# A change to a kernel

A Trainium2 kernel in raw Bass. Each change is traced through the code before it is run; then its result is given, and at the end why.

## The inputs

From the reference program:

~~~python
D_MODEL = 1024
BATCH = 1
SEQ = 256
DEPTH = 1
N_HEADS = 8
HEAD_DIM = 64
ATTN_WIDTH = N_HEADS * HEAD_DIM
ATTN_SCALE = HEAD_DIM ** -0.5
IDX_HEADS = 8
IDX_DIM = 64
IDX_SCALE = (IDX_HEADS ** -0.5) * (IDX_DIM ** -0.5)
TOPK_MAX = 256
Q_BLOCK = 128
CONV_CH = 512
CONV_WIDTH = 31
N_BRANCH = 2
N_BUCKETS = 32
MAX_DISTANCE = 128
N_EXPERTS = 32
TOP_K_EXPERTS = 4
D_EXPERT = 1024
SWIGLU_LIMIT = 7.0
SWIGLU_ALPHA = 1.702
PLE_DIM = 256
LN_EPS = 1e-5
DEEPNORM_ALPHA = (2 * DEPTH) ** 0.25
DEEPNORM_BETA = (8 * DEPTH) ** -0.25
IN_SPLITS = [ATTN_WIDTH, ATTN_WIDTH, ATTN_WIDTH, IDX_HEADS * IDX_DIM, IDX_DIM, IDX_HEADS,
             2 * CONV_CH, D_MODEL, D_MODEL]
IN_COLS = sum(IN_SPLITS)
kernel_name = "hybrid_dsa_conformer_moe_block"
_drawn_inputs = setup_inputs
def setup_inputs(seed: int = 0) -> dict:
    key = jax.random.key(seed)
    ks = jax.random.split(key, 26)
    f32 = jnp.float32
    def nrm(k, shape, fan_in, scale=1.0):
        return jax.random.normal(k, shape, f32) * (scale * fan_in ** -0.5)
    def small(k, shape, s=0.02):
        return jax.random.normal(k, shape, f32) * s
    L = DEPTH
    return {
        "x": jax.random.normal(ks[0], (BATCH, SEQ, D_MODEL), f32),
        "p": jax.random.normal(ks[1], (DEPTH, BATCH, SEQ, PLE_DIM), f32),
        "w_in": nrm(ks[2], (L, D_MODEL, IN_COLS), D_MODEL),
        "b_in": small(ks[3], (L, IN_COLS)),
        "w_o_attn": nrm(ks[4], (L, ATTN_WIDTH, D_MODEL), ATTN_WIDTH),
        "w_dw": nrm(ks[5], (L, CONV_WIDTH, CONV_CH), CONV_WIDTH),
        "b_dw": small(ks[6], (L, CONV_CH)),
        "conv_ln_g": 1.0 + small(ks[7], (L, CONV_CH)),
        "conv_ln_b": small(ks[8], (L, CONV_CH)),
        "w_o_conv": nrm(ks[9], (L, CONV_CH, D_MODEL), CONV_CH),
        "w_out": nrm(ks[10], (L, D_MODEL, D_MODEL), D_MODEL, DEEPNORM_BETA),
        "ln1_g": 1.0 + small(ks[11], (L, D_MODEL)),
        "ln1_b": small(ks[12], (L, D_MODEL)),
        "w_router": nrm(ks[13], (L, D_MODEL, N_EXPERTS), D_MODEL),
        "b_router": small(ks[14], (L, N_EXPERTS), 0.01),
        "w_gate_up": nrm(ks[15], (L, N_EXPERTS, D_MODEL, 2 * D_EXPERT), D_MODEL),
        "b_gate_up": small(ks[16], (L, N_EXPERTS, 2 * D_EXPERT)),
        "w_down": nrm(ks[17], (L, N_EXPERTS, D_EXPERT, D_MODEL), D_EXPERT, DEEPNORM_BETA),
        "b_down": small(ks[18], (L, N_EXPERTS, D_MODEL)),
        "w_ple_gate": nrm(ks[19], (L, D_MODEL, D_MODEL), D_MODEL),
        "w_ple_proj": nrm(ks[20], (L, PLE_DIM, D_MODEL), PLE_DIM, DEEPNORM_BETA),
        "ln2_g": 1.0 + small(ks[21], (L, D_MODEL)),
        "ln2_b": small(ks[22], (L, D_MODEL)),
        "rel_bias": small(ks[23], (N_BUCKETS, N_HEADS), 0.5),
    }
def setup_inputs(seed=0):
    import zlib
    import numpy as np
    out = dict(_drawn_inputs(seed))
    spreads = {}
    factors = {'b_dw': 3.281,
     'conv_ln_g': 4.217,
     'conv_ln_b': 4.547,
     'b_router': 3.382,
     'b_gate_up': 8.0,
     'b_down': 6.627,
     'ln2_g': 2.748,
     'ln2_b': 2.828}
    for name, (base, spread) in spreads.items():
        noise = np.random.default_rng([zlib.crc32(name.encode()), seed]).standard_normal(out[name].shape)
        drawn = base * np.exp(spread * noise) if base else spread * noise
        out[name] = __import__('jax').numpy.asarray(drawn.astype(out[name].dtype))
    for name, factor in factors.items():
        out[name] = (out[name] * factor).astype(out[name].dtype)
    return out
~~~

## The kernel

This version passes the check below. Parts that the changes do not touch are left out, as marked.

~~~python
import concourse.bass as bass
from concourse import mybir
from contextlib import ExitStack
import math
import numpy as np
D, S, P = 1024, 256, 128
NT = S // P
KD = D // P
H, HD = 8, 64
TOPK = min(256, S // 4)
IDX_SCALE = (8 ** -0.5) * (64 ** -0.5)
CW, CC = 31, 512
NB = 32
NE, TOPE = 32, 4
PD = 256
CAP = 64
LIMIT, SW_ALPHA = 7.0, 1.702
EPS = 1e-5
ALPHA = 2 ** 0.25
NEG = -1.0e30
BELOW = -3.0e38
TAKEN = -3.4e38
Q0, K0, V0, QI0 = 0, 512, 1024, 1536
KI0, WI0, CA0, CG0, GA0, GC0, IN_COLS = 2048, 2112, 2120, 2632, 3144, 4168, 5192
NS = 12
SLOT = 2048
CW256 = 256
FRONT = ([("in", QI0, 256), ("in", QI0 + 256, 256), ("in", KI0, 72)]
# ... lines 29 to 33 left out
NF = len(FRONT)
CPE = 12
NCHUNK = NF + NE * CPE
TILES = ["qi"] * 4 + ["q"] * 4 + ["k"] * 4 + ["a", "a", "g", "g"] * 2 + ["ga"] * 8 + ["gc"] * 8
def rel_bucket_onehot():
    dist = (S - 1) - np.arange(S + P)
    d = np.maximum(dist, 1).astype(np.float32)
    large = 16 + (np.log(d / np.float32(16)) / np.float32(math.log(128 / 16)) * np.float32(16)).astype(np.int32)
    bucket = np.where(dist < 16, dist, np.minimum(large, NB - 1))
    return ((bucket[None, :] == np.arange(NB)[:, None]) & (dist >= 0)[None, :]).astype(np.float32)
BANK_ORDER = (0, 2, 1, 3)
class Tally:
    def __init__(self, start=0):
        self.n = start
    def up(self, k=1):
        self.n += k
        return self.n
def program(nc, x, xT, pT, w_in, bT, bki, b_in, w_oa, w_oc, w_out, dwT, convT, ln1g, ln1b, w_r, b_r,
            w_gu, bguT, w_dn, b_dn, w_pg, w_pp, ln2g, ln2b, relb, onehot, out, table, counts_dram):
    F32, I32, U32 = mybir.dt.float32, mybir.dt.int32, mybir.dt.uint32
    ALU, ACT, AX = mybir.AluOpType, mybir.ActivationFunctionType, mybir.AxisListType
    ctx = ExitStack()
    with ctx:
        def sb(name, shape, dt=F32):
            return ctx.enter_context(nc.sbuf_tensor(name, shape, dt))
        def sem(name):
            return ctx.enter_context(nc.semaphore(name))
        ring = sb("ring", [P, NS, SLOT])
        arena = sb("arena", [P, 27400])
        bank = [ctx.enter_context(nc.psum_tensor(f"bank{i}", [P, 512], F32)) for i in range(8)]
        def view(at, n):
            return arena[:, at:at + n]
# ... lines 66 to 75 left out
        U = CW - 1 + S
# ... lines 77 to 95 left out
        XT = view(o, 1024).rearrange("p (k q c) -> p k q c", k=KD, q=2)
        hsb = view(o + 1024, 2048)
        gt = view(o + 3072, 512).rearrange("p (f c) -> p f c", f=8)
        up = view(o + 3584, 512).rearrange("p (f c) -> p f c", f=8)
        sg = view(o + 4096, 512).rearrange("p (f c) -> p f c", f=8)
        act_sb = view(o + 4608, 512).rearrange("p (f c) -> p f c", f=8)
        ysb = view(o + 5120, 1024)
        G2 = view(o + 6144, 512).rearrange("p (q t) -> p q t", q=2)
        sel = view(o + 6656, 256).rearrange("p (t q c) -> p t q c", t=NT, q=2)
# ... lines 105 to 107 left out
        ident, flip, upper, ones = (view(o + P * j, P) for j in range(4))
        o += 512
        iota_c = view(o, CAP)
        iota_e = view(o + 64, NE)
# ... lines 112 to 126 left out
        NEP = NE + 2
        mask = view(o + 392, NT * NEP).rearrange("p (t e) -> p t e", t=NT)
        gate = view(o + 460, NT * NEP).rearrange("p (t e) -> p t e", t=NT)
        slot1 = view(o + 528, NT * NEP).rearrange("p (t e) -> p t e", t=NT)
        rl = view(o + 596, NT * NE).rearrange("p (t e) -> p t e", t=NT)
        br = view(o + 660, NE)
        bgu = view(o + 692, NE * 16).rearrange("p (e f) -> p e f", e=NE)
        selg = view(o + 1204, 512).rearrange("p (q t h c) -> p q t h c", q=2, t=NT, h=2)
        assert o + 1716 <= 27400
        relb_sb = sb("relb_sb", [NB, H])
        oneh_sb = sb("oneh_sb", [NB, S + P])
        tab_sb = sb("tab_sb", [H, S + P])
        wr_sb = sb("wr_sb", [P, KD, NE])
        idxu = sb("idxu", [P, NT, 8], U32)
        cnt_i = sb("cnt_i", [P, NE], I32)
        bd_sb = view(15736, 1024)[0:NE, :]
        gT_sb = view(16760, 256)[0:NE, :]
        pT_sb = view(17016, 512).rearrange("p (k t) -> p k t", k=2)
        wpp_sb = view(6144, 2048).rearrange("p (k d) -> p k d", k=2)
        vb = view(13688, 512)
        arrived = [sem(f"slot{i}_arrived") for i in range(NS)]
        chunk_used = sem("chunk_used")
        small_in = sem("small_in")
# ... lines 150 to 174 left out
        var1, std1, x1_ready = sem("var1"), sem("std1"), sem("x1_ready")
        xt_done, x1T_out = sem("x1T_done"), sem("x1T_out")
        rl_done, rl_shift, rl_exp = sem("rl_done"), sem("rl_shift"), sem("rl_exp")
        mask_ready, cum_done, cnt_ready, cnt_out = sem("mask_ready"), sem("cum_done"), sem("cnt_ready"), sem("cnt_out")
        selg_ready, selg_part, sel_ready = sem("selg_ready"), sem("selg_part"), sem("sel_ready")
        gath_done, xt_half, xt_ready = sem("gath_done"), sem("xt_half"), sem("xt_ready")
        gT_done, gT_out, bias_done, acc_out = sem("gT_done"), sem("gT_out"), sem("bias_done"), sem("acc_out")
        sgt_done, g2_out, gu_done, h_out = sem("sgt_done"), sem("g2_out"), sem("gu_done"), sem("h_out")
        comb_done, t_done, t_read = sem("comb_done"), sem("t_done"), sem("t_read")
        sw_biased, sw_summed, sw_prod = sem("sw_biased"), sem("sw_summed"), sem("sw_prod")
        sig_in, sig_out, act_ready = sem("sig_in"), sem("sig_out"), sem("act_ready")
        d_done, y_half, y_sb_out = sem("d_done"), sem("y_half"), sem("y_sb_out")
# ... lines 187 to 189 left out
        def wslot(i):
            return ring[:, i % NS, :]
# ... lines 192 to 213 left out
        def expert_used(e, c):
            if c == KD - 1:
                return gu_done, e * 4 + 4
            if c == CPE - 1:
                return d_done, e + 1
            return chunk_used, e * (CPE - 2) + (c + 1 if c < KD else c)
        def expert_slot(c):
            w = wslot(NF + c)
            return w if c < KD else w.rearrange("p (k d) -> p k d", k=2)
        with nc.Block() as block:
            @block.sync
            def _(sp):
                sp.dma_start(xT_sb, xT.rearrange("(k p) t -> p k t", p=P)).then_inc(xT_in, 16)
                for i, (what, c0, n) in enumerate(FRONT):
                    if i >= NS:
                        sp.wait_ge(*front_used(i - NS))
                    sp.dma_start(w_view(i), src[what][:, c0:c0 + n].rearrange("(k p) c -> p k c", p=P)
                                 ).then_inc(arrived[i % NS], 16)
                for c in range(CPE):
                    i = NF + c
                    sp.wait_ge(*front_used(i - NS))
                    sp.dma_start(expert_slot(c), expert_chunk(0, c)).then_inc(arrived[i % NS], 16)
            @block.gpsimd
            def _(g):
                n = Tally()
                g.memset(ident, 0.0).then_inc(pool_chain, 1)
                g.memset(flip, 0.0).then_inc(pool_chain, 1)
                g.memset(upper, 1.0).then_inc(pool_chain, 1)
                g.memset(u_sb[:, :, 0:CW - 1], 0.0).then_inc(consts, 1)
                g.memset(ones, 1.0).then_inc(consts, 1)
                g.memset(epsc, EPS).then_inc(consts, 1)
                g.memset(mask[:, :, :], 0.0).then_inc(consts, 1)
                g.memset(gate[:, :, :], 0.0).then_inc(consts, 1)
                g.memset(slot1[:, :, :], 0.0).then_inc(consts, 1)
                g.iota(iota_c, [[1, CAP]], base=1, channel_multiplier=0,
                       allow_small_or_imprecise_dtypes=True).then_inc(consts, 1)
                g.iota(iota_e, [[1, NE]], base=0, channel_multiplier=0,
                       allow_small_or_imprecise_dtypes=True).then_inc(consts, 1)
                g.wait_ge(pool_chain, 3)
                g.affine_select(out=ident, in_=ident, compare_op=ALU.not_equal, fill=1.0, base=0,
                                pattern=[[-1, P]], channel_multiplier=1).then_inc(consts, 1)
                g.affine_select(out=flip, in_=flip, compare_op=ALU.not_equal, fill=1.0, base=-(P - 1),
                                pattern=[[1, P]], channel_multiplier=1).then_inc(consts, 1)
                g.affine_select(out=upper, in_=upper, compare_op=ALU.is_gt, fill=0.0, base=0,
                                pattern=[[1, P]], channel_multiplier=-1).then_inc(consts, 1)
                g.wait_ge(relu_used, 2 * H)
                g.affine_select(out=score[:, 0:P], in_=score[:, 0:P], compare_op=ALU.is_ge, fill=BELOW,
                                base=0, pattern=[[-1, P]], channel_multiplier=1).then_inc(score_masked, 1)
                g.affine_select(out=score[:, P:3 * P], in_=score[:, P:3 * P], compare_op=ALU.is_ge, fill=BELOW,
                                base=P, pattern=[[-1, S]], channel_multiplier=1).then_inc(score_masked, 1)
                g.wait_ge(chosen, 1)
                g.affine_select(out=amask[:, 0:P], in_=amask[:, 0:P], compare_op=ALU.is_ge, fill=NEG,
                                base=0, pattern=[[-1, P]], channel_multiplier=1).then_inc(amask_ready, 1)
                g.affine_select(out=amask[:, P:3 * P], in_=amask[:, P:3 * P], compare_op=ALU.is_ge, fill=NEG,
                                base=P, pattern=[[-1, S]], channel_multiplier=1).then_inc(amask_ready, 1)
            @block.tensor
            def _(pe):
# ... lines 271 to 415 left out
                mm.then_inc(rl_done, 1)
                pe.wait_ge(mask_ready, 2)
                pe.matmul(bank[5][:, 0:NE], upper, mask[:, 0, 0:NE], start=True, stop=True)
                pe.matmul(bank[5][:, NE:2 * NE], upper, mask[:, 1, 0:NE], start=True, stop=False)
                pe.matmul(bank[5][:, NE:2 * NE], ones, mask[:, 0, 0:NE], start=False, stop=True)
                pe.matmul(bank[5][:, 2 * NE:3 * NE], ones, mask[:, 0, 0:NE], start=True, stop=False)
                pe.matmul(bank[5][:, 2 * NE:3 * NE], ones, mask[:, 1, 0:NE], start=False, stop=True).then_inc(cum_done, 1)
            @block.scalar
            def _(a):
                a.dma_start(relb_sb[:, :], relb).then_inc(relb_in, 16)
                a.dma_start(oneh_sb[:, :], onehot).then_inc(relb_in, 16)
                a.dma_start(bT_sb, bT).then_inc(small_in, 16)
                a.dma_start(bki_sb, bki).then_inc(small_in, 16)
                a.dma_start(bwi, b_in[WI0:WI0 + 8].partition_broadcast(P)).then_inc(small_in, 16)
                a.dma_start(vb, b_in[V0:V0 + 512].partition_broadcast(P)).then_inc(small_in, 16)
                a.dma_start(dw, dwT.rearrange("p (a j) -> p a j", a=4)).then_inc(small_in, 16)
                a.dma_start(cv, convT.rearrange("p (j a) -> p j a", j=3)).then_inc(small_in, 16)
                a.dma_start(wr_sb[:, :, :], w_r.rearrange("(k p) e -> p k e", p=P)).then_inc(small_in, 16)
                a.dma_start(br, b_r.partition_broadcast(P)).then_inc(small_in, 16)
                a.dma_start(bgu, bguT.rearrange("p (e f) -> p e f", e=NE)).then_inc(small_in, 16)
                a.dma_start(x_sb, x.rearrange("(t p) d -> p t d", p=P)).then_inc(x_in, 16)
                a.wait_ge(tab_done, 1)
                a.activation(tab_sb[:, :], bank[7][0:H, 0:S + P], ACT.Identity).then_inc(tab_ready, 1)
                a.wait_ge(tab_ready, 1)
                a.dma_start(table, tab_sb[:, :]).then_inc(tab_out, 16)
                a.wait_ge(tab_out, 16)
                skew = bass.AP(tensor=table.tensor, offset=0, ap=[[1, P], [S + P, H], [1, S]])
                a.dma_start(hankel, skew).then_inc(hankel_in, 16)
                a.wait_ge(small_in, 16 * 9)
                cnt = Tally()
                def evac(dst, func, bias, scale=1.0):
                    n = cnt.n
                    a.wait_ge(tile_done, n + 1)
                    a.activation(dst, bank[n % 4][:, 0:S], func, bias=bias, scale=scale).then_inc(tile_out, 1)
                    cnt.up()
                for j in range(4):
# ... lines 452 to 521 left out
                            i.then_inc(a_chain, 1)
                a.wait_ge(rl_shift, 2)
                a.activation(rl[:, :, :], rl[:, :, :], ACT.Exp).then_inc(rl_exp, 1)
                a.wait_ge(cnt_ready, 1)
                a.dma_start(counts_dram, cnt_i[0:1, :]).then_inc(cnt_out, 16)
                a.wait_ge(cnt_out, 16)
            @block.vector
            def _(v):
                c = Tally()
                v.wait_ge(small_in, 16 * 9)
                nc.vector.tensor_scalar(bq, bT_sb[:, 4:8], 0.125, None, ALU.mult).then_inc(bq_ready, 1)
                v.wait_ge(wi_done, 2)
                nc.vector.tensor_tensor(wsc, bank[7][:, 0:16].rearrange("p (t h) -> p t h", t=NT),
                                        bwi.unsqueeze(1).to_broadcast([P, NT, 8]), ALU.add).then_inc(v_chain, 1)
                v.wait_ge(v_chain, c.up())
                nc.vector.tensor_scalar(wsc, wsc, IDX_SCALE, None, ALU.mult).then_inc(wi_out, 1)
# ... lines 538 to 689 left out
                c.up()
                v.wait_ge(cum_done, 1)
                for t in range(NT):
                    nc.vector.scalar_tensor_tensor(slot1[:, t, 0:NE], bank[5][:, t * NE:(t + 1) * NE], 1.0,
                                                   mask[:, t, 0:NE], ALU.add, ALU.mult).then_inc(v_chain, 1)
                    c.up()
                nc.vector.tensor_copy(cnt_i[:, :], bank[5][:, 2 * NE:3 * NE]).then_inc(cnt_ready, 1)
        def gather(pe, experts):
            for k in range(KD):
                for t in range(NT):
                    mm = pe.matmul(bank[4 + k // 4][:, (k % 4) * P:(k % 4 + 1) * P], x1[:, t, k * P:(k + 1) * P],
                                   sel[:, t, :, :], start=(t == 0), stop=(t == NT - 1))
            return mm
        def gate_up(pe, w, k, q, done=None):
# ... lines 704 to 710 left out
        def turn(pe, hh):
            for g in range(2):
                for f in range(4):
                    at = g * 1024 + (4 * hh + f) * P
                    mm = pe.transpose(bank[4 + 2 * hh + g][:, f * P:(f + 1) * P], hsb[:, at:at + P], ident)
            return mm
        def down(pe, w, f, kk):
            a = (f % 2) * CAP
            for n in range(2):
                mm = pe.matmul(bank[6 + n][a:a + CAP, :], act_sb[:, f, :], w[:, kk * 1024 + n * 512:kk * 1024 + (n + 1) * 512],
                               start=(f < 2), stop=(f >= 6))
            return mm
        def combine(pe, q, j):
            return pe.matmul(bank[4 + j % 2][:, :], G2[:, q, (j // 2) * P:(j // 2 + 1) * P],
                             ysb[:, (j % 2) * 512:(j % 2) * 512 + 512], start=True, stop=True)
        def acc_part(j):
            return acc[:, j // 2, (j % 2) * 512:(j % 2) * 512 + 512]
        def halves(b):
            return bank[b][:, :].rearrange("p (f h c) -> p f h c", f=4, h=2)
        def swiglu(v, e, hh, n):
# ... lines 731 to 747 left out
            v.wait_ge(sw_prod, n)
            v.wait_ge(sig_out, n)
            nc.vector.tensor_tensor(act_sb[:, fs, :], up[:, fs, :], sg[:, fs, :], ALU.mult).then_inc(act_ready, 1)
        def bgu_of(e, g, hh):
            at = g * 8 + 4 * hh
            return bgu[:, bass.ds(e, 1), at:at + 4].rearrange("p e f -> p (e f)").unsqueeze(2)
        with nc.Block() as block:
            @block.sync
            def _(sp):
                def load(e, c):
                    sp.wait_ge(*expert_used(e - 1, c))
                    if c < KD:
                        w = w_gu[bass.ds(e, 1), c * P:(c + 1) * P, :]
                        w = w.rearrange("e p d -> (e p) d")
                        dst = wslot(NF + c)
                    else:
                        w = w_dn[bass.ds(e, 1), (c - KD) * 256:(c - KD + 1) * 256, :]
                        w = w.rearrange("e (k p) d -> (e p) k d", p=P)
                        dst = wslot(NF + c).rearrange("p (k d) -> p k d", k=2)
                    sp.dma_start(dst, w).then_inc(arrived[(NF + c) % NS], 16)
                with sp.Fori(1, NE) as e:
                    for c in range(CPE):
                        load(e, c)
                for j in range(4):
                    i = NCHUNK + j
                    sp.wait_ge(*expert_used(NE - 1, j))
                    sp.dma_start(wslot(i).rearrange("p (k c) -> p k c", k=KD),
                                 w_pg[:, j * 256:(j + 1) * 256].rearrange("(k p) c -> p k c", p=P)
                                 ).then_inc(arrived[i % NS], 16)
            @block.gpsimd
            def _(g):
                g.memset(ysb, 0.0).then_inc(y_sb_out, 1)
                g.memset(G2[:, 1, :], 0.0).then_inc(g2_out, 1)
            @block.tensor
            def _(pe):
                pe.wait_ge(selg_ready, 1)
                gather(pe, 0).then_inc(gath_done, 1)
                for t in range(NT):
                    mm = pe.transpose(bank[6][0:NE, t * P:(t + 1) * P], gate[:, t, 0:NE], ident)
                mm.then_inc(gT_done, 1)
# ... lines 788 to 793 left out
                with pe.Fori(0, NE // 2) as i:
                    for q in range(2):
# ... lines 796 to 815 left out
                        for hh in range(2):
                            pe.wait_ge(h_out, e * 4 + (2 + 2 * hh))
                            if hh == 0:
                                pe.wait_ge(acc_out, e * 4 + 8)
                            turn(pe, hh).then_inc(t_done, 1)
                        if q == 1:
                            pe.wait_ge(selg_ready, i + 2)
                            pe.wait_ge(t_read, e * 2 + 1)
                            gather(pe, 0).then_inc(gath_done, 1)
                        pe.wait_ge(t_read, e * 2 + 2)
                        for f in range(8):
                            ch = NF + KD + f // 2
                            if f % 4 == 0:
                                pe.wait_ge(act_ready, e * 2 + (f // 4 + 1))
                            if f % 2 == 0:
                                pe.wait_ge(arrived[ch % NS], e * 16 + 16 * (ch // NS + 1))
# ... lines 832 to 841 left out
            def _(a):
                a.dma_start(lng, ln2g.partition_broadcast(P)).then_inc(ln_in, 16)
                a.dma_start(lnb, ln2b.partition_broadcast(P)).then_inc(ln_in, 16)
                def xt_out(n):
                    a.wait_ge(gath_done, n)
                    for b in range(2):
                        a.activation(XT[:, 4 * b:4 * b + 4, :, :],
                                     bank[4 + b][:, :].rearrange("p (k q c) -> p k q c", k=4, q=2),
                                     ACT.Identity).then_inc(xt_half if b == 0 else xt_ready, 1)
                xt_out(1)
                a.wait_ge(gT_done, 1)
                a.activation(gT_sb, bank[6][0:NE, 0:S], ACT.Identity).then_inc(gT_out, 1)
                with a.Fori(0, NE // 2) as i:
                    for q in range(2):
                        e = i * 2 + q
                        a.wait_ge(sgt_done, e + 1)
                        a.activation(G2[:, q, :], bank[4][:, 0:S], ACT.Identity).then_inc(g2_out, 1)
                        for n, b in enumerate(BANK_ORDER):
                            a.wait_ge(gu_done, e * 4 + (n + 1))
                            a.activation(hsb[:, b * 512:(b + 1) * 512], bank[b][:, :], ACT.Identity).then_inc(h_out, 1)
                        for hh in range(2):
                            a.wait_ge(sig_in, e * 2 + (hh + 1))
                            a.activation(sg[:, 4 * hh:4 * hh + 4, :], gt[:, 4 * hh:4 * hh + 4, :], ACT.Sigmoid,
                                         scale=SW_ALPHA).then_inc(sig_out, 1)
                        if q == 1:
                            xt_out(i + 2)
                        a.wait_ge(d_done, e + 1)
                        for n in range(2):
                            a.activation(ysb[:, n * 512:(n + 1) * 512], bank[6 + n][:, :], ACT.Identity
                                         ).then_inc(y_half if n == 0 else y_sb_out, 1)
            @block.vector
            def _(v):
                def select(first, n0):
                    nc.vector.tensor_tensor(sel[:, :, :, :],
                                            iota_c.unsqueeze(1).unsqueeze(1).to_broadcast([P, NT, 2, CAP]),
                                            slot1[:, :, bass.ds(first, 2)].unsqueeze(3).to_broadcast([P, NT, 2, CAP]),
                                            ALU.is_equal).then_inc(sel_ready, 1)
                    v.wait_ge(sel_ready, n0)
                    for q in range(2):
                        for t in range(NT):
                            nc.vector.tensor_tensor(
                                selg[:, q, t, :, :], sel[:, t, q:q + 1, :].to_broadcast([P, 2, CAP]),
                                gate[:, t, bass.ds(first + q, 1)].unsqueeze(2).to_broadcast([P, 2, CAP]),
                                ALU.mult).then_inc(selg_ready if (q, t) == (1, 1) else selg_part, 1)
                select(0, 1)
                for j in range(4):
                    v.wait_ge(bias_done, j + 1)
                    nc.vector.scalar_tensor_tensor(acc_part(j), x1[:, j // 2, (j % 2) * 512:(j % 2) * 512 + 512], ALPHA,
                                                   bank[j][:, :], ALU.mult, ALU.add).then_inc(acc_out, 1)
                with v.Fori(0, NE // 2) as i:
                    for q in range(2):
                        e = i * 2 + q
                        if q == 1:
                            v.wait_ge(sgt_done, e + 1)
                            select(e + 1, i + 2)
                        for j in range(4):
                            v.wait_ge(comb_done, e * 4 + (j + 1))
                            v.wait_ge(acc_out, e * 4 + (j + 1))
                            nc.vector.tensor_tensor(acc_part(j), bank[4 + j % 2][:, :], acc_part(j), ALU.add
                                                    ).then_inc(acc_out, 1)
                        for hh in range(2):
                            swiglu(v, e, hh, e * 2 + (hh + 1))
                for j in range(4):
                    v.wait_ge(comb_done, 4 * NE + j + 1)
                    v.wait_ge(acc_out, 4 * NE + j + 1)
                    nc.vector.tensor_tensor(acc_part(j), bank[4 + j % 2][:, :], acc_part(j), ALU.add
                                            ).then_inc(acc_out, 1)
        with nc.Block() as block:
            @block.tensor
            def _(pe):
                for t in range(NT):
                    for k in range(KD):
                        mm = pe.transpose(bank[2 * t + k // 4][:, (k % 4) * P:(k % 4 + 1) * P],
                                          acc[:, t, k * P:(k + 1) * P], ident)
                        if k % 4 == 3:
                            mm.then_inc(hT_done, 1)
                for t in range(NT):
                    pe.wait_ge(hT_out, 2 * t + 2)
                    for j in range(4):
                        i = NCHUNK + j
                        if t == 0:
                            wait_chunk(pe, i)
                        w = wslot(i).rearrange("p (k c) -> p k c", k=KD)
                        for k in range(KD):
                            mm = pe.matmul(bank[4 + 2 * t + j // 2][:, (j % 2) * 256:(j % 2) * 256 + 256],
                                           hT[:, k, t * P:(t + 1) * P], w[:, k, :], start=(k == 0), stop=(k == KD - 1))
                        if j % 2 == 1:
                            mm.then_inc(pg_done, 1)
            @block.scalar
            def _(a):
                for n in range(4):
                    a.wait_ge(hT_done, n + 1)
                    a.activation(hT[:, 4 * (n % 2):4 * (n % 2) + 4, (n // 2) * P:(n // 2 + 1) * P],
                                 bank[n][:, :].rearrange("p (k t) -> p k t", k=4), ACT.Identity).then_inc(hT_out, 1)
                for n in range(4):
                    a.wait_ge(pg_done, n + 1)
                    a.activation(pge[:, n // 2, (n % 2) * 512:(n % 2) * 512 + 512], bank[4 + n][:, :], ACT.Sigmoid
                                 ).then_inc(pge_ready, 1)
                for t in range(NT):
                    a.wait_ge(var2, t + 1)
                    a.activation(rstd[:, t:t + 1], mv[:, t, 1:2], ACT.Sqrt, bias=epsc).then_inc(std2, 1)
            @block.vector
            def _(v):
                c = Tally()
                for t in range(NT):
                    for j in range(2):
                        at = slice(j * 512, (j + 1) * 512)
                        v.wait_ge(pge_ready, 2 * t + j + 1)
                        nc.vector.tensor_tensor(pge[:, t, at], pge[:, t, at], pple[:, t, at], ALU.mult).then_inc(t_chain, 1)
                        v.wait_ge(t_chain, c.up())
                        nc.vector.tensor_tensor(pge[:, t, at], pge[:, t, at], acc[:, t, at], ALU.add).then_inc(t_chain, 1)
                        v.wait_ge(t_chain, c.up())
                        nc.vector.bn_stats(stats[:, t, j, :], pge[:, t, at]).then_inc(t_chain, 1)
                        v.wait_ge(t_chain, c.up())
                    nc.vector.bn_aggr(mv[:, t, :], stats[:, t, :, :]).then_inc(var2, 1)
                    v.wait_ge(std2, t + 1)
                    nc.vector.reciprocal(rstd[:, t:t + 1], rstd[:, t:t + 1]).then_inc(t_chain, 1)
                    v.wait_ge(t_chain, c.up())
                    nc.vector.tensor_scalar(pge[:, t, :], pge[:, t, :], mv[:, t, 0:1], rstd[:, t:t + 1],
                                            ALU.subtract, ALU.mult).then_inc(t_chain, 1)
                    v.wait_ge(t_chain, c.up())
                    v.wait_ge(ln_in, 64)
                    nc.vector.tensor_tensor(pge[:, t, :], pge[:, t, :], lng, ALU.mult).then_inc(t_chain, 1)
                    v.wait_ge(t_chain, c.up())
                    nc.vector.tensor_tensor(pge[:, t, :], pge[:, t, :], lnb, ALU.add).then_inc(out_ready, 1)
            @block.sync
            def _(sp):
                for t in range(NT):
                    sp.wait_ge(out_ready, t + 1)
                    sp.dma_start(out[t * P:(t + 1) * P, :], pge[:, t, :]).then_inc(out_done, 16)
                sp.wait_ge(out_done, 32)
_INS = ["x", "xT", "pT", "w_in", "bT", "bki", "b_in", "w_oa", "w_oc", "w_out", "dwT", "convT", "ln1g", "ln1b", "w_r",
        "b_r", "w_gu", "bguT", "w_dn", "b_dn", "w_pg", "w_pp", "ln2g", "ln2b", "relb", "onehot"]
def kernel(x, p, w_in, b_in, w_o_attn, w_dw, b_dw, conv_ln_g, conv_ln_b, w_o_conv, w_out, ln1_g, ln1_b,
           w_router, b_router, w_gate_up, b_gate_up, w_down, b_down, w_ple_gate, w_ple_proj, ln2_g, ln2_b, rel_bias):
    import numpy as _np
# ... lines 978 to 980 left out
    def rows(a):
        return _np.asarray(a).reshape(-1, P).T
# ... lines 983 to 992 left out
        "w_gu": w_gate_up[0], "bguT": rows(_np.asarray(b_gate_up[0]).reshape(-1)), "w_dn": w_down[0],
        "b_dn": b_down[0], "w_pg": w_ple_gate[0], "w_pp": w_ple_proj[0], "ln2g": ln2_g[0], "ln2b": ln2_b[0],
        "relb": rel_bias, "onehot": rel_bucket_onehot(),
    }
    nc = _bacc.Bacc("TRN2", target_bir_lowering=False, num_devices=1)
    arrays, args = {}, []
    for name in _INS:
        a = _np.ascontiguousarray(given[name])
        arrays[f"in_{name}"] = a
        args.append(nc.dram_tensor(f"in_{name}", a.shape, _mybir.dt.from_np(a.dtype), kind="ExternalInput").ap())
    out = nc.dram_tensor("out_0", (S, D), _mybir.dt.float32, kind="ExternalOutput").ap()
    table = nc.dram_tensor("bias_table", (H, S + P), _mybir.dt.float32, kind="Internal").ap()
    counts = nc.dram_tensor("expert_counts", (1, NE), _mybir.dt.int32, kind="Internal").ap()
    program(nc, *args, out, table, counts)
    r = _run(nc, [arrays], core_ids=[0])
    return r.results[0]["out_0"].reshape(1, S, D)
~~~

## The check

Each version is built for the chip and then run in the instruction-level simulator with its race detector on. The run must end, and the outputs must be finite and agree with the reference within bounds. A version can fail by a data race, a semaphore race, a deadlock, NaN or inf, wrong values, a read of memory that it has not written, or a refusal by the build. The simulator fills memory that was never written with NaN and refuses most reads of bytes that still belong to an earlier tile.

## Change 1, to the kernel above

~~~diff
--- before.py
+++ after.py
@@ -20,6 +20,9 @@
 NEG = -1.0e30
 BELOW = -3.0e38
 TAKEN = -3.4e38
+NPASS = S // CAP
+MORE = (NPASS - 1) * NE
+LIST = NT * P * TOPE // CAP
 Q0, K0, V0, QI0 = 0, 512, 1024, 1536
 KI0, WI0, CA0, CG0, GA0, GC0, IN_COLS = 2048, 2112, 2120, 2632, 3144, 4168, 5192
 NS = 12
@@ -41,7 +44,10 @@
     large = 16 + (np.log(d / np.float32(16)) / np.float32(math.log(128 / 16)) * np.float32(16)).astype(np.int32)
     bucket = np.where(dist < 16, dist, np.minimum(large, NB - 1))
     return ((bucket[None, :] == np.arange(NB)[:, None]) & (dist >= 0)[None, :]).astype(np.float32)
+OV_SLOTS = [(NCHUNK + 4 + j) % NS for j in range(NS - 4)]
 BANK_ORDER = (0, 2, 1, 3)
+def further_passes():
+    return np.stack([np.repeat(np.arange(1, NPASS) * CAP, NE), np.tile(np.arange(NE), NPASS - 1)], axis=1).astype(np.float32)
 class Tally:
     def __init__(self, start=0):
         self.n = start
@@ -49,7 +55,7 @@
         self.n += k
         return self.n
 def program(nc, x, xT, pT, w_in, bT, bki, b_in, w_oa, w_oc, w_out, dwT, convT, ln1g, ln1b, w_r, b_r,
-            w_gu, bguT, w_dn, b_dn, w_pg, w_pp, ln2g, ln2b, relb, onehot, out, table, counts_dram):
+            w_gu, bguT, w_dn, b_dn, w_pg, w_pp, ln2g, ln2b, relb, onehot, passes, out, table):
     F32, I32, U32 = mybir.dt.float32, mybir.dt.int32, mybir.dt.uint32
     ALU, ACT, AX = mybir.AluOpType, mybir.ActivationFunctionType, mybir.AxisListType
     ctx = ExitStack()
@@ -132,13 +138,17 @@
         br = view(o + 660, NE)
         bgu = view(o + 692, NE * 16).rearrange("p (e f) -> p e f", e=NE)
         selg = view(o + 1204, 512).rearrange("p (q t h c) -> p q t h c", q=2, t=NT, h=2)
-        assert o + 1716 <= 27400
+        need = view(o + 1716, 1)[0:MORE, :]
+        pass_c = view(o + 1717, 2)[0:MORE, :]
+        above, expert_no = pass_c[:, 0:1], pass_c[:, 1:2]
+        place = view(o + 1719, LIST)[0:MORE, :]
+        assert o + 1735 <= 27400
         relb_sb = sb("relb_sb", [NB, H])
         oneh_sb = sb("oneh_sb", [NB, S + P])
         tab_sb = sb("tab_sb", [H, S + P])
         wr_sb = sb("wr_sb", [P, KD, NE])
         idxu = sb("idxu", [P, NT, 8], U32)
-        cnt_i = sb("cnt_i", [P, NE], I32)
+        more = sb("more", [1, LIST + 1], I32)
         bd_sb = view(15736, 1024)[0:NE, :]
         gT_sb = view(16760, 256)[0:NE, :]
         pT_sb = view(17016, 512).rearrange("p (k t) -> p k t", k=2)
@@ -175,7 +185,10 @@
         var1, std1, x1_ready = sem("var1"), sem("std1"), sem("x1_ready")
         xt_done, x1T_out = sem("x1T_done"), sem("x1T_out")
         rl_done, rl_shift, rl_exp = sem("rl_done"), sem("rl_shift"), sem("rl_exp")
-        mask_ready, cum_done, cnt_ready, cnt_out = sem("mask_ready"), sem("cum_done"), sem("cnt_ready"), sem("cnt_out")
+        mask_ready, cum_done, more_ready = sem("mask_ready"), sem("cum_done"), sem("more_ready")
+        rank_done, list_done, ov_used = sem("rank_done"), sem("list_done"), sem("ov_used")
+        ov_in = [sem(f"ov{i}_in") for i in range(len(OV_SLOTS))]
+        slot_moved = sem("slot_moved")
         selg_ready, selg_part, sel_ready = sem("selg_ready"), sem("selg_part"), sem("sel_ready")
         gath_done, xt_half, xt_ready = sem("gath_done"), sem("xt_half"), sem("xt_ready")
         gT_done, gT_out, bias_done, acc_out = sem("gT_done"), sem("gT_out"), sem("bias_done"), sem("acc_out")
@@ -220,6 +233,19 @@
         def expert_slot(c):
             w = wslot(NF + c)
             return w if c < KD else w.rearrange("p (k d) -> p k d", k=2)
+        def ov_slot(c):
+            w = ring[:, OV_SLOTS[c % len(OV_SLOTS)], :]
+            return w if c < KD else w.rearrange("p (k d) -> p k d", k=2)
+        def ov_arrived(r, c):
+            NO = len(OV_SLOTS)
+            if c % NO >= CPE - NO:
+                return r * 16 + 16
+            return r * 32 + (16 if c < NO else 32)
+        def expert_source(e, c):
+            if c < KD:
+                return w_gu[bass.ds(e, 1), c * P:(c + 1) * P, :].rearrange("e p d -> (e p) d")
+            w = w_dn[bass.ds(e, 1), (c - KD) * 256:(c - KD + 1) * 256, :]
+            return w.rearrange("e (k p) d -> (e p) k d", p=P)
         with nc.Block() as block:
             @block.sync
             def _(sp):
@@ -418,13 +444,23 @@
                 pe.matmul(bank[5][:, 0:NE], upper, mask[:, 0, 0:NE], start=True, stop=True)
                 pe.matmul(bank[5][:, NE:2 * NE], upper, mask[:, 1, 0:NE], start=True, stop=False)
                 pe.matmul(bank[5][:, NE:2 * NE], ones, mask[:, 0, 0:NE], start=False, stop=True)
-                pe.matmul(bank[5][:, 2 * NE:3 * NE], ones, mask[:, 0, 0:NE], start=True, stop=False)
-                pe.matmul(bank[5][:, 2 * NE:3 * NE], ones, mask[:, 1, 0:NE], start=False, stop=True).then_inc(cum_done, 1)
+                for j in range(NPASS - 1):
+                    for t in range(NT):
+                        mm = pe.matmul(bank[6][j * NE:(j + 1) * NE, 0:1], mask[:, t, 0:NE], ones[:, 0:1],
+                                       start=(t == 0), stop=(t == NT - 1))
+                mm.then_inc(cum_done, 1)
+                pe.wait_ge(more_ready, 1)
+                pe.matmul(bank[7][0:MORE, 0:1], upper[0:MORE, 0:MORE], need, start=True, stop=True).then_inc(rank_done, 1)
+                pe.wait_ge(more_ready, 2)
+                pe.matmul(bank[6][0:1, 0:LIST], expert_no, place, start=True, stop=True)
+                pe.matmul(bank[6][0:1, LIST:LIST + 1], need, ones[0:MORE, 0:1], start=True, stop=True
+                          ).then_inc(list_done, 1)
             @block.scalar
             def _(a):
                 a.dma_start(relb_sb[:, :], relb).then_inc(relb_in, 16)
                 a.dma_start(oneh_sb[:, :], onehot).then_inc(relb_in, 16)
                 a.dma_start(bT_sb, bT).then_inc(small_in, 16)
+                a.dma_start(pass_c, passes).then_inc(small_in, 16)
                 a.dma_start(bki_sb, bki).then_inc(small_in, 16)
                 a.dma_start(bwi, b_in[WI0:WI0 + 8].partition_broadcast(P)).then_inc(small_in, 16)
                 a.dma_start(vb, b_in[V0:V0 + 512].partition_broadcast(P)).then_inc(small_in, 16)
@@ -441,7 +477,7 @@
                 a.wait_ge(tab_out, 16)
                 skew = bass.AP(tensor=table.tensor, offset=0, ap=[[1, P], [S + P, H], [1, S]])
                 a.dma_start(hankel, skew).then_inc(hankel_in, 16)
-                a.wait_ge(small_in, 16 * 9)
+                a.wait_ge(small_in, 16 * 10)
                 cnt = Tally()
                 def evac(dst, func, bias, scale=1.0):
                     n = cnt.n
@@ -522,13 +558,10 @@
                             i.then_inc(a_chain, 1)
                 a.wait_ge(rl_shift, 2)
                 a.activation(rl[:, :, :], rl[:, :, :], ACT.Exp).then_inc(rl_exp, 1)
-                a.wait_ge(cnt_ready, 1)
-                a.dma_start(counts_dram, cnt_i[0:1, :]).then_inc(cnt_out, 16)
-                a.wait_ge(cnt_out, 16)
             @block.vector
             def _(v):
                 c = Tally()
-                v.wait_ge(small_in, 16 * 9)
+                v.wait_ge(small_in, 16 * 10)
                 nc.vector.tensor_scalar(bq, bT_sb[:, 4:8], 0.125, None, ALU.mult).then_inc(bq_ready, 1)
                 v.wait_ge(wi_done, 2)
                 nc.vector.tensor_tensor(wsc, bank[7][:, 0:16].rearrange("p (t h) -> p t h", t=NT),
@@ -693,8 +726,14 @@
                     nc.vector.scalar_tensor_tensor(slot1[:, t, 0:NE], bank[5][:, t * NE:(t + 1) * NE], 1.0,
                                                    mask[:, t, 0:NE], ALU.add, ALU.mult).then_inc(v_chain, 1)
                     c.up()
-                nc.vector.tensor_copy(cnt_i[:, :], bank[5][:, 2 * NE:3 * NE]).then_inc(cnt_ready, 1)
-        def gather(pe, experts):
+                nc.vector.tensor_tensor(need, bank[6][0:MORE, 0:1], above, ALU.is_gt).then_inc(more_ready, 1)
+                v.wait_ge(more_ready, 1)
+                v.wait_ge(rank_done, 1)
+                nc.vector.tensor_scalar(place, iota_e[0:MORE, 0:LIST], bank[7][0:MORE, 0:1], need, ALU.is_equal, ALU.mult
+                                        ).then_inc(more_ready, 1)
+                v.wait_ge(list_done, 1)
+                nc.vector.tensor_copy(more[:, :], bank[6][0:1, 0:LIST + 1])
+        def gather(pe):
             for k in range(KD):
                 for t in range(NT):
                     mm = pe.matmul(bank[4 + k // 4][:, (k % 4) * P:(k % 4 + 1) * P], x1[:, t, k * P:(k + 1) * P],
@@ -751,20 +790,24 @@
         def bgu_of(e, g, hh):
             at = g * 8 + 4 * hh
             return bgu[:, bass.ds(e, 1), at:at + 4].rearrange("p e f -> p (e f)").unsqueeze(2)
+        def select(v, first, n0):
+            nc.vector.tensor_tensor(sel[:, :, :, :],
+                                    iota_c.unsqueeze(1).unsqueeze(1).to_broadcast([P, NT, 2, CAP]),
+                                    slot1[:, :, bass.ds(first, 2)].unsqueeze(3).to_broadcast([P, NT, 2, CAP]),
+                                    ALU.is_equal).then_inc(sel_ready, 1)
+            v.wait_ge(sel_ready, n0)
+            for q in range(2):
+                for t in range(NT):
+                    nc.vector.tensor_tensor(
+                        selg[:, q, t, :, :], sel[:, t, q:q + 1, :].to_broadcast([P, 2, CAP]),
+                        gate[:, t, bass.ds(first + q, 1)].unsqueeze(2).to_broadcast([P, 2, CAP]),
+                        ALU.mult).then_inc(selg_ready if (q, t) == (1, 1) else selg_part, 1)
         with nc.Block() as block:
             @block.sync
             def _(sp):
                 def load(e, c):
                     sp.wait_ge(*expert_used(e - 1, c))
-                    if c < KD:
-                        w = w_gu[bass.ds(e, 1), c * P:(c + 1) * P, :]
-                        w = w.rearrange("e p d -> (e p) d")
-                        dst = wslot(NF + c)
-                    else:
-                        w = w_dn[bass.ds(e, 1), (c - KD) * 256:(c - KD + 1) * 256, :]
-                        w = w.rearrange("e (k p) d -> (e p) k d", p=P)
-                        dst = wslot(NF + c).rearrange("p (k d) -> p k d", k=2)
-                    sp.dma_start(dst, w).then_inc(arrived[(NF + c) % NS], 16)
+                    sp.dma_start(expert_slot(c), expert_source(e, c)).then_inc(arrived[(NF + c) % NS], 16)
                 with sp.Fori(1, NE) as e:
                     for c in range(CPE):
                         load(e, c)
@@ -781,7 +824,7 @@
             @block.tensor
             def _(pe):
                 pe.wait_ge(selg_ready, 1)
-                gather(pe, 0).then_inc(gath_done, 1)
+                gather(pe).then_inc(gath_done, 1)
                 for t in range(NT):
                     mm = pe.transpose(bank[6][0:NE, t * P:(t + 1) * P], gate[:, t, 0:NE], ident)
                 mm.then_inc(gT_done, 1)
@@ -821,7 +864,7 @@
                         if q == 1:
                             pe.wait_ge(selg_ready, i + 2)
                             pe.wait_ge(t_read, e * 2 + 1)
-                            gather(pe, 0).then_inc(gath_done, 1)
+                            gather(pe).then_inc(gath_done, 1)
                         pe.wait_ge(t_read, e * 2 + 2)
                         for f in range(8):
                             ch = NF + KD + f // 2
@@ -871,19 +914,7 @@
                                          ).then_inc(y_half if n == 0 else y_sb_out, 1)
             @block.vector
             def _(v):
-                def select(first, n0):
-                    nc.vector.tensor_tensor(sel[:, :, :, :],
-                                            iota_c.unsqueeze(1).unsqueeze(1).to_broadcast([P, NT, 2, CAP]),
-                                            slot1[:, :, bass.ds(first, 2)].unsqueeze(3).to_broadcast([P, NT, 2, CAP]),
-                                            ALU.is_equal).then_inc(sel_ready, 1)
-                    v.wait_ge(sel_ready, n0)
-                    for q in range(2):
-                        for t in range(NT):
-                            nc.vector.tensor_tensor(
-                                selg[:, q, t, :, :], sel[:, t, q:q + 1, :].to_broadcast([P, 2, CAP]),
-                                gate[:, t, bass.ds(first + q, 1)].unsqueeze(2).to_broadcast([P, 2, CAP]),
-                                ALU.mult).then_inc(selg_ready if (q, t) == (1, 1) else selg_part, 1)
-                select(0, 1)
+                select(v, 0, 1)
                 for j in range(4):
                     v.wait_ge(bias_done, j + 1)
                     nc.vector.scalar_tensor_tensor(acc_part(j), x1[:, j // 2, (j % 2) * 512:(j % 2) * 512 + 512], ALPHA,
@@ -893,7 +924,7 @@
                         e = i * 2 + q
                         if q == 1:
                             v.wait_ge(sgt_done, e + 1)
-                            select(e + 1, i + 2)
+                            select(v, e + 1, i + 2)
                         for j in range(4):
                             v.wait_ge(comb_done, e * 4 + (j + 1))
                             v.wait_ge(acc_out, e * 4 + (j + 1))
@@ -906,6 +937,97 @@
                     v.wait_ge(acc_out, 4 * NE + j + 1)
                     nc.vector.tensor_tensor(acc_part(j), bank[4 + j % 2][:, :], acc_part(j), ALU.add
                                             ).then_inc(acc_out, 1)
+        NO = len(OV_SLOTS)
+        with nc.Block() as block:
+            @block.sync
+            def _(sp):
+                n_more = sp.value_load(more[0:1, LIST:LIST + 1], min_val=0, max_val=LIST)
+                with sp.If(n_more > 0):
+                    with sp.Fori(0, n_more) as r:
+                        e = sp.value_load(more[0:1, bass.ds(r, 1)], min_val=0, max_val=NE - 1)
+                        for c in range(CPE):
+                            last = (CPE + c - NO if c < CPE - NO else c if c < NO else CPE + c - NO)
+                            sp.wait_ge(ov_used, r * CPE + (last + 1))
+                            sp.dma_start(ov_slot(c), expert_source(e, c)).then_inc(ov_in[c % NO], 16)
+            @block.tensor
+            def _(pe):
+                n_more = pe.value_load(more[0:1, LIST:LIST + 1], min_val=0, max_val=LIST)
+                with pe.If(n_more > 0):
+                    pe.sem_inc(ov_used, CPE)
+                    with pe.Fori(0, n_more) as r:
+                        pe.wait_ge(selg_ready, r + (NE // 2 + 2))
+                        for t in range(NT):
+                            mm = pe.transpose(bank[4][:, t * P:(t + 1) * P],
+                                              selg[:, 0, t, :, :].rearrange("p h c -> p (h c)"), ident)
+                        mm.then_inc(sgt_done, 1)
+                        pe.wait_ge(g2_out, r + (NE + 2))
+                        gather(pe).then_inc(gath_done, 1)
+                        pe.wait_ge(xt_ready, r + (NE // 2 + 2))
+                        for k in range(KD):
+                            pe.wait_ge(ov_in[k % NO], ov_arrived(r, k))
+                            mm = gate_up(pe, ring[:, OV_SLOTS[k % NO], :], k, 0, gu_done)
+                            if k < KD - 1:
+                                mm.then_inc(ov_used, 1)
+                        pe.sem_inc(ov_used, 1)
+                        pe.wait_ge(h_out, r * 4 + (4 * NE + 4))
+                        for hh in range(2):
+                            turn(pe, hh).then_inc(t_done, 1)
+                        pe.wait_ge(t_read, r * 2 + (2 * NE + 2))
+                        pe.wait_ge(act_ready, r * 2 + (2 * NE + 2))
+                        for f in range(8):
+                            c = KD + f // 2
+                            if f % 2 == 0:
+                                pe.wait_ge(ov_in[c % NO], ov_arrived(r, c))
+                            mm = down(pe, ring[:, OV_SLOTS[c % NO], :], f, f % 2)
+                            if f % 2 == 1 and f < 7:
+                                mm.then_inc(ov_used, 1)
+                        mm.then_inc(d_done, 1)
+                        pe.sem_inc(ov_used, 1)
+                        pe.wait_ge(y_sb_out, r + (NE + 2))
+                        for j in range(4):
+                            if j >= 2:
+                                pe.wait_ge(acc_out, r * 4 + (4 * NE + 7 + j))
+                            combine(pe, 0, j).then_inc(comb_done, 1)
+            @block.scalar
+            def _(a):
+                n_more = a.value_load(more[0:1, LIST:LIST + 1], min_val=0, max_val=LIST)
+                with a.If(n_more > 0):
+                    with a.Fori(0, n_more) as r:
+                        a.wait_ge(sgt_done, r + (NE + 1))
+                        a.activation(G2[:, 0, :], bank[4][:, 0:S], ACT.Identity).then_inc(g2_out, 1)
+                        a.wait_ge(gath_done, r + (NE // 2 + 2))
+                        for b in range(2):
+                            a.activation(XT[:, 4 * b:4 * b + 4, :, :],
+                                         bank[4 + b][:, :].rearrange("p (k q c) -> p k q c", k=4, q=2),
+                                         ACT.Identity).then_inc(xt_half if b == 0 else xt_ready, 1)
+                        for n, b in enumerate(BANK_ORDER):
+                            a.wait_ge(gu_done, r * 4 + (4 * NE + n + 1))
+                            a.activation(hsb[:, b * 512:(b + 1) * 512], bank[b][:, :], ACT.Identity).then_inc(h_out, 1)
+                        for hh in range(2):
+                            a.wait_ge(sig_in, r * 2 + (2 * NE + hh + 1))
+                            a.activation(sg[:, 4 * hh:4 * hh + 4, :], gt[:, 4 * hh:4 * hh + 4, :], ACT.Sigmoid,
+                                         scale=SW_ALPHA).then_inc(sig_out, 1)
+                        a.wait_ge(d_done, r + (NE + 1))
+                        for n in range(2):
+                            a.activation(ysb[:, n * 512:(n + 1) * 512], bank[6 + n][:, :], ACT.Identity
+                                         ).then_inc(y_half if n == 0 else y_sb_out, 1)
+            @block.vector
+            def _(v):
+                n_more = v.value_load(more[0:1, LIST:LIST + 1], min_val=0, max_val=LIST)
+                with v.If(n_more > 0):
+                    with v.Fori(0, n_more) as r:
+                        e = v.value_load(more[0:1, bass.ds(r, 1)], min_val=0, max_val=NE - 1)
+                        nc.vector.tensor_scalar(slot1[:, :, bass.ds(e, 1)], slot1[:, :, bass.ds(e, 1)], float(CAP),
+                                                None, ALU.subtract).then_inc(slot_moved, 1)
+                        v.wait_ge(slot_moved, r + 1)
+                        select(v, e, r + (NE // 2 + 2))
+                        for hh in range(2):
+                            swiglu(v, e, hh, r * 2 + (2 * NE + hh + 1))
+                        for j in range(4):
+                            v.wait_ge(comb_done, r * 4 + (4 * NE + 5 + j))
+                            v.wait_ge(acc_out, r * 4 + (4 * NE + 5 + j))
+                            nc.vector.tensor_tensor(acc_part(j), bank[4 + j % 2][:, :], acc_part(j), ALU.add
+                                                    ).then_inc(acc_out, 1)
         with nc.Block() as block:
             @block.tensor
             def _(pe):
@@ -971,7 +1093,7 @@
                     sp.dma_start(out[t * P:(t + 1) * P, :], pge[:, t, :]).then_inc(out_done, 16)
                 sp.wait_ge(out_done, 32)
 _INS = ["x", "xT", "pT", "w_in", "bT", "bki", "b_in", "w_oa", "w_oc", "w_out", "dwT", "convT", "ln1g", "ln1b", "w_r",
-        "b_r", "w_gu", "bguT", "w_dn", "b_dn", "w_pg", "w_pp", "ln2g", "ln2b", "relb", "onehot"]
+        "b_r", "w_gu", "bguT", "w_dn", "b_dn", "w_pg", "w_pp", "ln2g", "ln2b", "relb", "onehot", "passes"]
 def kernel(x, p, w_in, b_in, w_o_attn, w_dw, b_dw, conv_ln_g, conv_ln_b, w_o_conv, w_out, ln1_g, ln1_b,
            w_router, b_router, w_gate_up, b_gate_up, w_down, b_down, w_ple_gate, w_ple_proj, ln2_g, ln2_b, rel_bias):
     import numpy as _np
@@ -993,6 +1115,7 @@
         "w_gu": w_gate_up[0], "bguT": rows(_np.asarray(b_gate_up[0]).reshape(-1)), "w_dn": w_down[0],
         "b_dn": b_down[0], "w_pg": w_ple_gate[0], "w_pp": w_ple_proj[0], "ln2g": ln2_g[0], "ln2b": ln2_b[0],
         "relb": rel_bias, "onehot": rel_bucket_onehot(),
+        "passes": further_passes(),
     }
     nc = _bacc.Bacc("TRN2", target_bir_lowering=False, num_devices=1)
     arrays, args = {}, []
@@ -1002,7 +1125,6 @@
         args.append(nc.dram_tensor(f"in_{name}", a.shape, _mybir.dt.from_np(a.dtype), kind="ExternalInput").ap())
     out = nc.dram_tensor("out_0", (S, D), _mybir.dt.float32, kind="ExternalOutput").ap()
     table = nc.dram_tensor("bias_table", (H, S + P), _mybir.dt.float32, kind="Internal").ap()
-    counts = nc.dram_tensor("expert_counts", (1, NE), _mybir.dt.int32, kind="Internal").ap()
-    program(nc, *args, out, table, counts)
+    program(nc, *args, out, table)
     r = _run(nc, [arrays], core_ids=[0])
     return r.results[0]["out_0"].reshape(1, S, D)
~~~

### Trace

1. Hunks in order.
- Constants: `NPASS`=4, `MORE`=96, `LIST`=2*128*4/64=16.
- `OV_SLOTS` is eight ring slots. `further_passes` is a [96,2] input, and `counts_dram` goes.
- Arena: `need`, `pass_c` and `place` at o+1716 to o+1734. `cnt_i` becomes `more` [1,17] I32.
- Semaphores: `cnt_ready` and `cnt_out` go; `more_ready`, `rank_done`, `list_done`, `ov_used`, eight `ov_in` and `slot_moved` come.
- New helpers: `ov_slot`, `ov_arrived`, `expert_source`.
- PE: totals move from bank 5 to column 0 of bank 6; a rank goes to bank 7 and a list to bank 6.
- ACT: one more `small_in` load, waits go 9 to 10, counts store removed.
- DVE: `need`, `place`, `more`.
- `select` is hoisted, `gather` loses an argument, and `load` uses the helpers.
- A new block holds overflow passes on four engines under `If(n_more > 0)`.

2. Space and inputs. `more` takes 68 bytes where `cnt_i` took 128. The ring is 98304 bytes, the arena 109600, and the small tensors 32+1536+1536+1024+64+68=4260. The sum is 212164, below about 208 KiB. The arena grows by 19 columns under an assert; o is in lines left out, so that bound cannot be formed. Semaphores grow by 11 net; the total is also partly left out.

3. `small_in`: the increments are bT, pass_c, bki, bwi, vb, dw, cv, wr, br, bgu, ten in all, and both printed waits are `16 * 10`. Whether a left-out wait still says 9 is not visible.

4. Counts. `pe.matmul(bank[6][j * NE:(j + 1) * NE, 0:1], mask[:, t, 0:NE], ones[:, 0:1], ...)`: M=32, K=128, N=1, output partitions 0, 32 and 64. Do the three groups clear one another? The Trainium skill's PSUM page puts a zero region at bank times 32-partition quadrant, so each group has its own. The two matmuls of each j add `mask` over both token tiles. The start partitions are legal column tiles. Earlier use of banks 6 and 7 is partly in left-out lines.

5. `need`: row j*32+e holds the count of expert e; `above` is (j+1)*64 and `expert_no` is e, by `np.repeat` and `np.tile`. The comparison is legal: one PSUM input, one SBUF. `pass_c` arrived before DVE's first instruction through the wait of 160.

6. Rank. `upper` keeps i-p>0, so row m of `upper.T @ need` sums rows below m, an exclusive rank. PE waits `more_ready` 1 first; DVE waits `rank_done` before reading bank 7. `place` compares `iota_e[0:96,0:16]` with the rank and multiplies by `need`; both pointer scalars are fp32, and `need` was waited on. A rank never exceeds 15: each overflow pass takes more than 64 assignments out of 1024. Closed.

7. List. After `more_ready` 2, PE writes columns 0:16 and then column 16 of bank 6, partition 0. The second `start=True` clears bits of the first, but nothing accumulates there afterwards, so the data stays. The DVE read of the counts finished before `more_ready` 1. Is `more` visible later? `tensor_copy(more[:, :], ...)` has no increment. It is the last DVE instruction of its block, and two block boundaries separate it from `value_load`. `slot1` likewise reaches `select` in the next block with no explicit wait on its last increments; for `more` the block end is the join.

8. Removed counts: `cnt_ready` and `cnt_out` lose both sides; bank 5 columns 64:96 lose writer and reader together. `load` keeps destination, source and wait through the helpers. `select` is the same text with `v` passed in.

9. Handover counts into the new block. `selg_ready`: 1 before the loop plus 16 gives 17; r=0 waits 18. `gath_done` 17, wait 18. `g2_out` 1+32, wait 34. `y_sb_out` 33, wait 34. `h_out` 128, wait 132. `acc_out` 4+128+4=136; r=0, j=2 waits 137, the first new addition; DVE j=0 waits 133, already held. `comb_done` 4*NE+4, wait 133. These agree.

10. Ring slots. 384 is a multiple of 12, so `NCHUNK % NS` equals `NF % NS`; `w_pg` holds the slots of expert chunks 0..3 and `OV_SLOTS` those of chunks 4..11. They are disjoint, so the gate weights still in flight are safe.

11. Reuse inside a pass: chunks 0..7 take overflow slots 0..7, and 8..11 take 0..3. The credit starts at 12. At r=0, c=0: `last`=4, wait 5, held. c=8: `last`=12, wait 13, chunk 0 used. c=11: wait 16, chunk 3 used. Correct.

12. Reuse across passes: at r=1, c=0 the slot was last taken by chunk 8 of pass 0, whose use brings the credit to 12+9=21. The code gives `last` = 12+0-8 = 4, a wait of 12+5=17, which is chunk 4 of pass 0. Chunk 8 is read only after `turn` and `swiglu`. So the load of pass 1 would overwrite slot 0 before `down` reads it, perhaps while the load of chunk 8 is still in flight, with both raising `ov_in[0]`. For c=4..7 the count r*12+c+1 names the right chunk. This is a real fault whenever `n_more` is 2 or more.

13. Second suspicion: `pe.sem_inc(ov_used, 1)` follows the k=7 matmuls instead of being attached to them. The PSUM page warns that a sequencer increment need not mean completion. It stands in for chunk 7 and could let a load go early; it is reached only when `n_more` is at least 1.

14. Is the body reached? 256*4/32 = 32 assignments per expert on average, with a spread near 5 if routing is even; 64 is twice the mean. A shared component in `x1`, from the scaled convolution norm, could widen the counts. The earlier version has no pass beyond CAP slots: with `iota_c` 1..64, assignments beyond 64 match no slot and their expert output is dropped. That version agrees with the reference, which points to all counts being at most 64, though a few dropped rows inside loose bounds cannot be excluded.

15. With zero overflow: `need` is all 0, rank 0, `place` = 0, `more` all 0. Each engine loads column 16 as 0, inside `max_val`, and skips. `ov_used` and `ov_in` are never waited on. `acc` reaches the final block as before.

16. Weighing. The wrong `last` for c<4 is certain to race at two or more overflow passes, and the trailing `sem_inc` is weaker; both lie behind `n_more > 0`. On the always-run path the riskiest new access is the reuse of bank 6 for counts and then the list, closed by `pe.wait_ge(more_ready, 2)`. The forecast is a pass because the counts most likely stay within 64; the main alternative is a data race on the overflow slots.

Verdict before the run: it passes the check (chance of passing: 64 in 100).

### Result

The version failed with a semaphore race.

~~~text
SemaphoreRace: PE (I-2553) increments semaphore 179:ov_used from 19 to 20 and is not ordered after SP (I-3117)'s wait for it >= 13, which can be met by PE (I-2513) (incremented it to 13) and also by this update: on hardware the wait may pass after either.
~~~

## Trying a fix

Step 13 found it. By count, 19 to 20 is the unattached `pe.sem_inc(ov_used, 1)` for chunk 7; SP's 13 awaits chunk 0. Chunks 7 and 11 need completion counts: `gu_done` and `d_done` supply them. Step 12's wrong `last` is mended too.

~~~diff
--- before.py
+++ after.py
@@ -242,4 +242,12 @@
                 return r * 16 + 16
             return r * 32 + (16 if c < NO else 32)
+        def ov_free(r, c):
+            NO = len(OV_SLOTS)
+            if c == CPE - NO - 1:
+                return d_done, r + NE
+            if c == KD - 1:
+                return gu_done, r * 4 + 4 * NE
+            n = c + NO if c < CPE - NO else c + 1 if c < NO else CPE - 2 + c - NO + 1
+            return ov_used, r * (CPE - 2) + n
         def expert_source(e, c):
             if c < KD:
@@ -947,6 +955,5 @@
                         e = sp.value_load(more[0:1, bass.ds(r, 1)], min_val=0, max_val=NE - 1)
                         for c in range(CPE):
-                            last = (CPE + c - NO if c < CPE - NO else c if c < NO else CPE + c - NO)
-                            sp.wait_ge(ov_used, r * CPE + (last + 1))
+                            sp.wait_ge(*ov_free(r, c))
                             sp.dma_start(ov_slot(c), expert_source(e, c)).then_inc(ov_in[c % NO], 16)
             @block.tensor
@@ -954,5 +961,5 @@
                 n_more = pe.value_load(more[0:1, LIST:LIST + 1], min_val=0, max_val=LIST)
                 with pe.If(n_more > 0):
-                    pe.sem_inc(ov_used, CPE)
+                    pe.sem_inc(ov_used, CPE - 2)
                     with pe.Fori(0, n_more) as r:
                         pe.wait_ge(selg_ready, r + (NE // 2 + 2))
@@ -969,5 +976,4 @@
                             if k < KD - 1:
                                 mm.then_inc(ov_used, 1)
-                        pe.sem_inc(ov_used, 1)
                         pe.wait_ge(h_out, r * 4 + (4 * NE + 4))
                         for hh in range(2):
@@ -983,5 +989,4 @@
                                 mm.then_inc(ov_used, 1)
                         mm.then_inc(d_done, 1)
-                        pe.sem_inc(ov_used, 1)
                         pe.wait_ge(y_sb_out, r + (NE + 2))
                         for j in range(4):
~~~

Every `ov_used` increment after the opening credit of 10 now rides on a matmul, ten per pass. In pass 0, chunk 8 waits 11, when chunk 0 is used; in pass 1, chunk 0 waits 18, when chunk 8 is used. Chunks 3 and 7 wait `d_done` and `gu_done`, already held at pass 0. The other handover counts agree. The risk left is a fault later in the overflow body, or in the left-out lines of `gate_up` and `swiglu`. Chance of passing: 85 in 100.

The patched version passed the check.

The message names the detached increment for chunk 7, and with `gu_done` and `d_done` standing for chunks 7 and 11 the check passes. The lines that raise `gu_done` inside `gate_up` are left out, so that part of the fix cannot be read from the printed code. The cure gives up nothing of the overflow passes, and both `sem_inc` lines that stood for a read are gone. The new counts for chunks 0 to 3 matter from the second pass on, and no run tested them alone or shows that `n_more` reached 2; the patched version was not run on a chip.

## Why change 1 failed

The Trainium skill's PSUM page gives the rule: semaphore operations run on the sequencer, which waits for earlier instructions to be dispatched, not completed. The bare increment placed after the k loop can therefore land before the attached increment of chunk 0 and supply the count for which SP waits at c=8.

The DMA of chunk 8 could then overwrite the slot while chunk 0 is still being read. By that page a chip is exposed too (not run).

The second `sem_inc`, after `d_done`, was just as detached, but it stood among the increments to 21 through 24 in pass 0, and no printed wait on `ov_used` has such a threshold. In the starting kernel, the printed `expert_used` followed chunks 7 and 11 through `gu_done` and `d_done`. The overflow body attaches `d_done` to the last `down` matmul and hands `gu_done` to `gate_up`.

The trace in hindsight. Step 13 quoted the right line and page, but tied the increment only to chunk 7. It never asked which earlier count the `sem_inc` could stand in for, and step 16 called it weaker. Step 11 was false at the very wait that raced: it read the wait at c=8 as "chunk 0 used" and closed with "Correct", though the `sem_inc` can meet that wait as well.

Step 14 then went wrong: "points to all counts being at most 64". Passing within bounds does not show that nothing was dropped. The failing run executed increments inside the overflow body, so `n_more` was at least 1. The printed code alone did not settle the counts, but it made the race certain once the body was entered, so the pass rested on a guess.

Step 12 stands: at r=1, c=0 the wait is 17, while chunk 8's use gives 21. That fault needs two passes and was not shown by the failing run. The patched version does not have it: with the credit at 10, `c + NO if c < CPE - NO` gives 18 there, the count that chunk 8 of pass 0 brings.

To carry over. Where a change counts slot reuse on one semaphore, check that every increment that stands for a read is attached to the engine instruction that reads the slot or to a later one of that engine, or comes after a wait, a drain or a block end that covers that read. A bare `sem_inc` after matmul increments can stand in for any of them that has not yet completed, unless a wait, a drain or a block end orders it after them.
